# A change to a kernel

A Trainium2 kernel in raw Bass. Each change is traced through the code before it is run; then its result is given, and at the end why.

## The inputs

From the reference program:

~~~python
D_MODEL = 1024
BATCH = 1
SEQ = 256
DEPTH = 2
HEAD_DIM = 64
Q_BLOCK = 128
NSA_HEADS = 8
NSA_KV_HEADS = 2
CMP_LEN = 32
CMP_STRIDE = 16
CMP_HIDDEN = 256
SLC_LEN = 64
SLC_TOPN = 16
NSA_WINDOW = 512
FORCE_SCORE = 1e4
SB_HEADS = 4
SWA_HEADS = 4
SWA_KV_HEADS = 2
SWA_WINDOW = 128
NUM_BUCKETS = 32
MAX_DISTANCE = 128
N_BIAS_HEADS = NSA_HEADS + SWA_HEADS
D_FF = 2816
NORM_EPS = 1e-6
NEG_INF = -1e30
N_BRANCHES = 3
SPLIT_SIZES = (
    NSA_HEADS * HEAD_DIM,
    NSA_KV_HEADS * HEAD_DIM, NSA_KV_HEADS * HEAD_DIM,
    NSA_KV_HEADS * HEAD_DIM, NSA_KV_HEADS * HEAD_DIM,
    NSA_KV_HEADS * HEAD_DIM, NSA_KV_HEADS * HEAD_DIM,
    3 * NSA_HEADS,
    SB_HEADS * HEAD_DIM, SB_HEADS * HEAD_DIM, SB_HEADS * HEAD_DIM,
    SWA_HEADS * HEAD_DIM, SWA_KV_HEADS * HEAD_DIM, SWA_KV_HEADS * HEAD_DIM,
    N_BRANCHES * D_MODEL,
)
D_IN = sum(SPLIT_SIZES)
SPLIT_POINTS = tuple(int(p) for p in np.cumsum(SPLIT_SIZES)[:-1])
GRID_W = 64
CTX_LEN = 256
EPS = 1e-6
def setup_inputs(seed=0):
    out = dict(first_inputs(seed))
    for name, value in second_inputs(seed + 1).items():
        if name != "x":
            out[name + "_2"] = value
    return out
def setup_inputs(seed=0):
    import zlib
    import numpy as np
    out = dict(_drawn_inputs(seed))
    spreads = {}
    factors = {'ffn1_norm': 3.906,
     'mix_norm': 3.49,
     'nsa_q_norm': 8.0,
     'nsa_k_norm': 8.0,
     'swa_q_norm': 8.0,
     'swa_k_norm': 8.0,
     'swa_sinks': 62.592,
     'ffn2_norm': 4.733,
     'norm_mix_g_2': 4.305,
     'norm_mlp_g_2': 25.041,
     'hy_conv_b_2': 4.547,
     'attn_sink_2': 8.0,
     'final_g_2': 20.576,
     'ret_log_rate_2': 27.712,
     'od_w_in_2': 8.0,
     'od_w_out_2': 8.0}
    for name, (base, spread) in spreads.items():
        noise = np.random.default_rng([zlib.crc32(name.encode()), seed]).standard_normal(out[name].shape)
        drawn = base * np.exp(spread * noise) if base else spread * noise
        out[name] = jnp.asarray(drawn.astype(out[name].dtype))
    for name, factor in factors.items():
        out[name] = (out[name] * factor).astype(out[name].dtype)
    return out
~~~

## The kernel

This version passes the check below. Parts that the changes do not touch are left out, as marked.

~~~python
import concourse.bass as bass
from concourse import mybir
from contextlib import ExitStack
import numpy as np
F32 = mybir.dt.float32
F32R = mybir.dt.float32r
ALU = mybir.AluOpType
ACT = mybir.ActivationFunctionType
AX = mybir.AxisListType
NEG = -1e30
EPS = 1e-6
MARKS = []
DEBUG = None
DBG_NC = None
class Queue:
    def __init__(self, sem):
        self.sem, self.items, self.n, self.seen = sem, [], 0, {}
    def wait(self, *after):
        for token in after:
            if isinstance(token, list):
                self.wait(*token)
            elif token is not None and self.seen.get(token[0].name, 0) < token[1]:
                self.seen[token[0].name] = token[1]
                self.items.append((None, token))
    def put(self, instruction, *after):
        self.wait(*after)
        self.items.append((instruction, None))
    def op(self, instruction, *after):
        self.wait(*after)
        self.n += 1
        self.items.append((instruction, (self.sem, 1)))
        return (self.sem, self.n)
    def dma(self, instruction, sem, *after):
        self.wait(*after)
        self.items.append((instruction, (sem[0], 16)))
        sem[1] += 16
        return (sem[0], sem[1])
    def last(self):
        return (self.sem, self.n)
    def run(self, eng):
        for instruction, token in self.items:
# ... lines 42 to 116 left out
LOW = AHEAD * (2048 + 4096) + 8192
HIGH = 53200 - LOW
def build(nc, t, out):
    ctx = ExitStack()
    with ctx:
        plain, rounded = [], []
        for i, n in enumerate((LOW, HIGH)):
            at = (nc.sbuf_base + 31) // 32 * 32
            plain.append(ctx.enter_context(nc.sbuf_tensor(f"plain{i}", [128, n], F32)))
            rounded.append(nc.alloc_sbuf_tensor_at(f"rounded{i}", [128, n], F32R, offset=at))
        mem = dict(f=plain, r=rounded,
                   banks=[ctx.enter_context(nc.psum_tensor(f"bank{i}", [128, 512], F32)) for i in range(8)],
                   flat=nc.dram_tensor("bias_rows", [12, 128 * 512], F32, kind="Internal"))
        sems = {}
        def sem(name):
            if name not in sems:
                sems[name] = ctx.enter_context(nc.semaphore(name))
            return sems[name]
        order = program(t, out, mem, sem, None)[1]
        queues, _ = program(t, out, mem, sem, order)
        block = ctx.enter_context(nc.Block())
        @block.sync
        def _(eng):
            queues["sp"].run(eng)
        @block.tensor
        def _(eng):
            queues["pe"].run(eng)
        @block.scalar
        def _(eng):
            queues["act"].run(eng)
        @block.vector
        def _(eng):
            queues["dve"].run(eng)
        @block.gpsimd
        def _(eng):
            queues["pool"].run(eng)
def program(t, out, mem, sem, order):
    queues = {n: Queue(sem(f"s_{n}")) for n in ("pe", "act", "dve", "pool", "sp")}
    pe, act, dve, pool, sp = (queues[n] for n in ("pe", "act", "dve", "pool", "sp"))
    MARKS.clear()
    def dump(name, ap, n):
        if DEBUG is not None and order is not None:
# ... lines 159 to 163 left out
            tk = load(d, ap, [sem("dbg_" + name), 0], [q.last() for q in (pe, act, dve, pool)])
            for q in (pe, act, dve, pool, sp):
                q.wait(tk)
    def mark(name):
        MARKS.append((name, sum(1 for x in pe.items if x[0])))
        if DEBUG is not None and order is not None and not name.startswith("  "):
            fence()
# ... lines 171 to 173 left out
            tk = load(d.rearrange("p (c n) -> p c n", c=8)[:, :, 0:w_], X[:, :, 0:w_], [sem("dbg_" + name), 0], [q.last() for q in (pe, act, dve, pool)])
            for q in (pe, act, dve, pool, sp):
                q.wait(tk)
    banks, flat = mem["banks"], mem["flat"]
# ... lines 178 to 183 left out
    def seen(o, n):
        return split_words(o, n).bitcast(F32)
    RAW, SPLIT, HS = 0, AHEAD * 2048, AHEAD * (2048 + 4096)
    top, END = [LOW], LOW + HIGH
    def take(n):
        a = words(top[0], n)
        top[0] += n
        assert top[0] <= END, top[0]
        return a
    def take_split(n):
        o = top[0]
        take(2 * n)
        return seen(o, n), split_words(o, n), split_words(o + n, n)
    def grid(_t, **kw):
        (k, v), = kw.items()
        return _t.rearrange(f"p ({k} n) -> p {k} n", **{k: v})
    turn = [0]
    freed = [None] * 8
    def bank():
        i = turn[0] % 7
        turn[0] += 1
        return banks[i], i, freed[i]
    slot_sem = [[sem(f"s_raw{i}"), 0] for i in range(AHEAD)]
    raw_free, split_free = [None] * AHEAD, [None] * AHEAD
    taken, plan, loaded, emitted, done, held = [0], [], [0], [0], set(), [False]
    units = {}
    lows = [dve]
    def load_raw(m):
        parts, width, kind = order[m]
        i = m % AHEAD
        raw = words(RAW + 2048 * i, width)
        for lo, hi, off, n, k, src in parts:
            dst = raw[lo:hi, off:off + n]
            if callable(k):
                dst = k(dst)
            elif k > 1:
                dst = dst.rearrange("p (k n) -> p k n", k=k)
            units[m] = sp.dma(lambda e, dst=dst, src=src: e.dma_start(dst, src), slot_sem[i], raw_free[i])
    def split_raw(m):
        parts, width, kind = order[m]
        if kind == "raw":
            return
        i, ready = m % AHEAD, units[m]
        raw, o = words(RAW + 2048 * i, width), SPLIT + 4096 * i
        for a, n in ((0, width // 2), (width // 2, width - width // 2)):
            k1 = a_copy(split_words(o + a, n), raw[:, a:a + n], ready, split_free[i])
            k2 = tt(lows[0], split_words(o + 2048 + a, n), raw[:, a:a + n], seen(o + a, n), ALU.subtract, k1, ready,
                    split_free[i])
        raw_free[i] = units[m] = [k1, k2]
    def bring_more():
        while order is not None:
            m, n = loaded[0], emitted[0]
            if m < len(order) and (m < AHEAD or (m - AHEAD in done if order[m - AHEAD][2] == "raw" else m - AHEAD < n)):
                load_raw(m)
                loaded[0] += 1
            elif n < m and (n < AHEAD or n - AHEAD in done) and not held[0]:
                split_raw(n)
                emitted[0] += 1
            else:
                return
    def hold():
        held[0] = True
    class Unit:
        def __init__(self, parts, width, kind="split"):
            held[0] = False
            bring_more()
            self.m, self.kind = taken[0], kind
            taken[0] += 1
            plan.append((parts, width, kind))
            self.i = self.m % AHEAD
            if order is not None:
                self.ready = units[self.m]
            else:
                self.ready = None
            self.width = width
            self.raw = words(RAW + 2048 * self.i, width)
        def part(self, k, c0, n=128):
            o = SPLIT + 4096 * self.i + k * self.cols + c0
            return split_words(o, n), split_words(o + 2048, n)
        def free(self, token):
# ... lines 264 to 268 left out
            bring_more()
    def gather(k, *parts, kind="split"):
        cols = sum(p[1] for p in parts)
        lots, at = [], 0
        for src, n in parts:
            lots.append((0, 128, 0, k * cols,
                         lambda d, at=at, n=n: d.rearrange("p (k n) -> p k n", k=k)[:, :, at:at + n],
                         src.rearrange("(k p) n -> p k n", p=128)))
            at += n
# ... lines 278 to 280 left out
    def unit(w, k0, k, c0, n, kind="split"):
# ... lines 282 to 285 left out
    def fence():
        tokens = [q.last() for q in (pe, act, dve, pool)]
        for q in (pe, act, dve, pool):
            q.wait(tokens)
        return tokens
    def mms(steps, *after):
        pe.wait(*after)
        for s in steps[:-1]:
            pe.put(lambda e, s=s: e.matmul(s[0], s[1], s[2], start=s[3], stop=s[4]), *s[5:])
        s = steps[-1]
        return pe.op(lambda e: e.matmul(s[0], s[1], s[2], start=s[3], stop=s[4]), *s[5:])
    def accumulate(dst, pairs, *after, first=True, last=True):
        n = len(pairs)
        return mms([(dst, p[0], p[1], first and i == 0, last and i == n - 1) + tuple(p[2:])
                    for i, p in enumerate(pairs)], *after)
    def split_sum(dst, pairs, *after, first=True, last=True):
# ... lines 302 to 304 left out
        return accumulate(dst, flat_, *after, first=first, last=last)
    def split_sums(tiles, *after):
        n = len(tiles[0][1])
        pe.wait(*after)
        for i in range(n):
            for dst, pairs in tiles:
                k = split_sum(dst, pairs[i:i + 1], first=i == 0, last=i == n - 1)
        return k
    def transposes(steps, *after):
        pe.wait(*after)
# ... lines 315 to 318 left out
    def a_act(o, i, f, *after, bias=0.0, scale=1.0, accum=None):
        if accum is None:
            return act.op(lambda e: e.activation(o, i, f, bias=bias, scale=scale), *after)
        return act.op(lambda e: e.activation(o, i, f, bias=bias, scale=scale, accum_out=accum), *after)
    def a_copy(o, i, *after, scale=1.0):
        return act.op(lambda e: e.activation(o, i, ACT.Copy, scale=scale), *after)
    def tt(q, o, a, b, op, *after):
        return q.op(lambda e: e.tensor_tensor(o, a, b, op), *after)
    def ts(q, o, a, s1, s2, op0, op1, *after):
        if op1 is None:
            return q.op(lambda e: e.tensor_scalar(o, a, s1, None, op0), *after)
        return q.op(lambda e: e.tensor_scalar(o, a, s1, s2, op0, op1), *after)
# ... lines 331 to 334 left out
    def d_copy(o, a, *after):
        return dve.op(lambda e: e.tensor_copy(o, a), *after)
    def load(dst, src, s, *after):
        return sp.dma(lambda e: e.dma_start(dst, src), s, *after)
    def split(hi_f, hi, lo, src, *after, q=None):
        k = a_copy(hi, src, *after)
        return [k, tt(q or dve, lo, src, hi_f, ALU.subtract, k, *after)]
    def rsqrt(r, m, tmp, *after):
        k = a_act(r, m, ACT.Sqrt, *after, bias=epsc)
# ... lines 344 to 346 left out
        k = ts(dve, tmp, tmp, -0.5, 1.5, ALU.mult, ALU.add, k)
# ... lines 348 to 350 left out
    strict, valid0 = base[:, 256:384], base[:, 384:385]
    sbmask = base[:, 385:769]
    ones, ones1024, ones512 = take(128), take(128), take(128)
    cols = take(360)
    sinks, asinks, lrate = take(8), take(8), take(8)
    epsc, onec, spare, nsinks, nasinks = take(1), take(1), take(1), take(8), take(8)
    relx = take(12)
    MODS = [grid(take(96), c=48) for _ in range(2)]
    GM = [grid(take(32), c=16) for _ in range(2)]
    adaA, adaB = take_split(160)[1:]
    X = grid(take(4096), c=8)
    rstd, sqs, sqt, ntmp = [None], [None], [None, None], [None, None]
    def scratch(n):
        rstd[0] = take(n)
        sqt[0], sqt[1] = take(n), take(n)
        ntmp[0], ntmp[1] = take(n), take(n)
        sqs[0] = ntmp[0]
        return top[0]
    BASE = top[0]
    PHASE = scratch(256)
    HSf = seen(HS, 8192).rearrange("p (a c n) -> p a c n", a=2, c=8)
    HSr = split_words(HS, 8192).rearrange("p (a c n) -> p a c n", a=2, c=8)
    def hx(k, lo, hi):
        return HSr[:, 0, k, lo:hi], HSr[:, 1, k, lo:hi]
    s_c = [sem("s_const"), 0]
    s_row = [sem("s_rows"), 0]
# ... lines 377 to 393 stand in the diff
        return a.rearrange("l (c p) -> (l c) p", p=128)
    def rows1(a):
        return a.rearrange("(c p) -> c p", p=128)
    at = 0
    for name, n in (("ffn1_norm", 16), ("mix_norm", 16), ("ffn2_norm", 16), ("norm_mix_g_2", 16),
                    ("norm_mlp_g_2", 16), ("final_g_2", 8), ("hy_conv_b_2", 12), ("hy_bias_2", 4),
                    ("c_2", 8), ("c_ctx_2", 8)):
        a = t[name]
        vec(0, at, name, rows1(a) if len(a.shape) == 1 else rowsof(a), n)
        at += n
    vec(1, 0, "ada_b_2", rowsof(t["ada_b_2"]), 96)
    vec(2, 0, "conv_w", t["hy_conv_w_2"].rearrange("a k (c p) -> (a k c) p", p=128), 36)
    at = 36
    vec(2, at, "cmp_pos", t["nsa_cmp_pos"].rearrange("l (m r) d -> (l m) (r d)", r=2), 32)
    at += 32
    for name in ("nsa_q_norm", "swa_q_norm", "nsa_k_norm", "swa_k_norm", "hy_freq_2", "hy_b1_2", "hy_b2_2"):
        place[name] = 240 + at
        n = t[name].shape[0]
        for half in range(2):
            row(R[2][at:at + n, half * 64:half * 64 + 64], t[name], s_vec[2])
        at += n
    nrows = [120, 96, at]
    row(sinks, t["swa_sinks"].rearrange("l h -> (l h)").partition_broadcast(128), s_row)
    row(asinks, t["attn_sink_2"].rearrange("l h -> (l h)").partition_broadcast(128), s_row)
# ... lines 418 to 429 stand in the diff
    k3 = pool.op(lambda e: e.memset(ones512, 1.0 / 512))
    k4 = pool.op(lambda e: e.memset(epsc, EPS))
    k5 = pool.op(lambda e: e.memset(relx[32:33, :], 1.0), k4)
    pool.op(lambda e: e.memset(onec, 1.0), k5)
# ... lines 434 to 476 stand in the diff
        for h in range(12):
            lhs = relb[h % 4]
            k = pool.op(lambda e, lhs=lhs, h=h: e.tensor_copy(lhs[0:33, :], relx[0:33, h:h + 1].to_broadcast([33, 128])),
                        row_tok, k5, rb_free[h % 4])
            b, i, fr = bank()
            half = 0 if h < 8 else 512
            k = mms([(b[:, :], lhs[0:33, :], onehot[0:33, half:half + 512], True, True)], k, row_tok, fr)
            rb_free[h % 4] = k
            freed[i] = k = a_copy(rrow[h % 4], b[:, :], k, flat_tok[h % 4])
            dst = flat[h, :].rearrange("(p n) -> p n", n=512)
            flat_tok[h % 4] = act.dma(lambda e, dst=dst, h=h: e.dma_start(dst, rrow[h % 4]), s_flat[h % 4], k)
            if h % 4 == 3:
                yield
# ... lines 490 to 496 stand in the diff
            self.lo, self.hi, self.c = lo, hi, 0
            self.sq, self.acc = scratch_ or ([v[:, 0:hi - lo] for v in sqt], sqs[0][:, 0:hi - lo])
            self.free, self.sum = [None, sums_done[0]], None
        def add(self, token):
            c = self.c
            s, acc = self.sq[c % 2], self.acc
            k = a_act(s, X[:, c, self.lo:self.hi], ACT.Square, token, self.free[c % 2])
            if c == 1:
                a_act(spare, epsc, ACT.Sqrt)
            if c == 0:
                self.free[0] = self.sum = pool.op(lambda e: e.tensor_copy(acc, s), k, sums_done[0])
            elif c < 7:
                self.free[c % 2] = self.sum = tt(pool, acc, acc, s, ALU.add, k, self.sum)
            else:
                self.k = k
            self.c += 1
        def flush(self):
            b = banks[7][:, self.lo:self.hi]
            mms([(b, ones1024, self.acc, True, False)], self.sum, freed[7])
            self.k = mms([(b, ones1024, self.sq[1], False, True)], self.k)
            return self.k
        def finish(self):
            return root(self.lo, self.hi, self.flush())
    def root(lo, hi, *after):
        r = rstd[0][:, lo:hi]
        freed[7] = k = a_act(r, banks[7][:, lo:hi], ACT.Sqrt, *after, bias=epsc)
        sums_done[0] = k = recip(r, r, k)
        return k
    class Pair:
        def __init__(self, a, b):
            self.a, self.b, self.lo, self.hi = a, b, 0, 512
        def finish(self):
            return root(0, 512, self.b.flush(), self.a.flush())
    class Context:
        def __init__(self):
            top[0] = PHASE + 22 * 512 + 1024
            self.cin = grid(take(2048), c=2)
            self.st = Stats(256, 512, ([take(256), take(256)], take(256)))
            f = [q.last() for q in (pe, act, dve, pool)]
            self.tok = load(self.cin, t["ctx_2"].rearrange("b (c p) d -> p (b c) d", p=128), s_x, f)
# ... lines 537 to 552 stand in the diff
        r = rstd[0]
        n = st.hi - st.lo
        res = []
        tf = [None, None]
        for c in range(8):
            tmp = ntmp[c % 2][:, 0:n]
            hi_f, hi, lo = HSf[:, 0, c, 0:n], HSr[:, 0, c, 0:n], HSr[:, 1, c, 0:n]
            kk = []
            for s in range(n // 256):
                ss = slice(256 * s, 256 * s + 256)
                kk.append(stt(tmp[:, ss], X[:, c, ss], w(c, s), r[:, ss], ALU.mult, ALU.mult, k, tf[c % 2]))
            if shift is None:
                kk = split(hi_f, hi, lo, tmp, kk, q=pool if c % 2 else dve)
            else:
                ka = [a_act(hi[:, 256 * s:256 * s + 256], tmp[:, 256 * s:256 * s + 256], ACT.Identity, kk[s],
                            bias=shift(c, s)) for s in range(n // 256)]
                kk = ka + [stt(lo[:, 256 * s:256 * s + 256], tmp[:, 256 * s:256 * s + 256], shift(c, s),
                               hi_f[:, 256 * s:256 * s + 256], ALU.add, ALU.subtract, ka[s]) for s in range(n // 256)]
            tf[c % 2] = kk
            res.append(kk)
        sums_done[0] = tf
        return res
    def ffn(l, name, st, filler=None):
        mark(f"{name}{l}")
        wg, wu, wd = (t[f"{name}_w_{n}"][l] for n in ("gate", "up", "down"))
        top[0] = PHASE
        hf, hr, lr = (grid(a, c=22) for a in take_split(22 * 256))
        sg = grid(take(4 * 256), c=4)
        hk = rms(st, lambda c, s: col(f"{name}_norm", l * 8 + c))
        sgf = [None] * 4
        hidk = [None] * 22
        for blk in range(11):
            g = unit(wg, 0, 8, blk * 256, 256)
            bs = [bank(), bank()]
            tiles = [(bs[j][0][:, 0:256], [(g.part(k, j * 128), hx(k, 0, 256), hk[k]) for k in range(8)])
# ... lines 588 to 594 left out
            if filler is not None:
                next(filler, None)
            u = unit(wu, 0, 8, blk * 256, 256)
            for j in range(2):
                b, i, fr = bs[j]
                c = blk * 2 + j
                k = split_sum(b[:, 256:512], [(u.part(k, j * 128), hx(k, 0, 256)) for k in range(8)], u.ready)
                s = c % 4
                ka = a_act(sg[:, s, :], b[:, 0:256], ACT.Silu, k, sgf[s])
                freed[i] = kd = tt(dve, sg[:, s, :], sg[:, s, :], b[:, 256:512], ALU.mult, ka)
                sgf[s] = hidk[c] = split(hf[:, c, :], hr[:, c, :], lr[:, c, :], sg[:, s, :], kd)
            u.free(k)
            if filler is not None:
                next(filler, None)
        st = Stats(0, 256)
        for blk in range(4):
            bs = [bank(), bank()]
            for k0, kn in ((0, 8), (8, 8), (16, 6)):
                u = unit(wd, k0, kn, blk * 256, 256)
                for j in range(2):
                    k = split_sum(bs[j][0][:, 0:256],
                                  [(u.part(kk, j * 128), (hr[:, k0 + kk, :], lr[:, k0 + kk, :]), hidk[k0 + kk])
                                   for kk in range(kn)], bs[j][2], u.ready, first=k0 == 0, last=k0 == 16)
                    if k0 == 16:
                        b, i, fr = bs[j]
                        o = blk * 2 + j
                        freed[i] = ko = stt(X[:, o, 0:256], b[:, 0:256], 0.5, X[:, o, 0:256], ALU.mult, ALU.add, k)
# ... lines 622 to 625 left out
                if filler is not None and not (blk == 3 and k0 == 16):
                    next(filler, None)
        if filler is not None:
            assert next(filler, None) is None
        return st
    def ada(l):
        mods, gm = MODS[l], GM[l]
        tmp = [take(256), take(256)]
        tf = [None, None]
        rest = None
        for blk in range(25):
            todo = rest
            if blk < 24:
                u = unit(t["ada_w_2"][l], 0, 8, blk * 256, 256)
                b, i, fr = bank()
                pairs = []
                for k in range(8):
                    wh, wl = u.part(k, 0, 256)
                    pairs += [(adaA[:, 4 * k:4 * k + 128], wh), (adaB[:, 4 * k:4 * k + 128], wl)]
                k = accumulate(b[:, 0:256], pairs, fr, u.ready)
                ka = a_copy(tmp[blk % 2][0:4, :], b[0:4, 0:256], k, tf[blk % 2])
                u.free(k)
                rest = (blk, b, i, ka)
            if todo is not None:
                n, b, i, k = todo
                s = n % 2
                tf[s] = k = transposes([(b[:, 256 + 4 * j:260 + 4 * j], tmp[s][0:4, j * 128:j * 128 + 128])
                                        for j in range(2)], k)
                v = b[:, 256:264].rearrange("p (j a) -> p j a", j=2)
                o = mods[:, 2 * n:2 * n + 2, :]
                bias = col("ada_b_2", l * 48 + 2 * n, 2).unsqueeze(2).to_broadcast([128, 2, 2])
                k = tt(dve, o, v[:, :, 0:2], bias, ALU.add, k)
                freed[i] = k = tt(dve, o, o, v[:, :, 2:4], ALU.add, k)
            yield
        stt(gm[:, 0:8, :], mods[:, 8:16, :], 1.0,
            col("norm_mix_g_2", l * 8, 8).unsqueeze(2).to_broadcast([128, 8, 2]), ALU.add, ALU.mult, k)
        stt(gm[:, 8:16, :], mods[:, 32:40, :], 1.0,
            col("norm_mlp_g_2", l * 8, 8).unsqueeze(2).to_broadcast([128, 8, 2]), ALU.add, ALU.mult, k)
    def softmax(v, nb, n, sb, st, k, bias, nsink=None, factor=None, ftok=None, bank_i=None, rq=None):
        nm, rs, es = st[:, 0, 0:nb], st[:, 1, 0:nb], st[:, 2, 0:nb]
        src = v
        if bias is not None:
            if rq is None:
# ... lines 669 to 674 left out
            src = sb
        k = dve.op(lambda e: e.tensor_reduce(nm, src, AX.X, ALU.max, negate=True), k)
        if nsink is not None:
            k = tt(dve, nm, nm, nsink, ALU.min, k)
        kx = k
        for j in range(nb):
            k = a_act(sb[:, j, :], src[:, j, :], ACT.Exp, kx, bias=nm[:, j:j + 1], accum=rs[:, j:j + 1])
        if bias is None:
            freed[bank_i] = k
        if nsink is not None:
            k2 = tt(dve, es, nm, nsink, ALU.subtract, kx)
            k2 = a_act(es, es, ACT.Exp, k2)
            k = tt(dve, rs, rs, es, ALU.add, k, k2)
        k = recip(rs, rs, k)
        if factor is not None:
            k = tt(dve, rs, rs, factor, ALU.mult, k, ftok)
        for j in range(nb):
            kk = ts(dve, sb[:, j, :], sb[:, j, :], rs[:, j:j + 1], None, ALU.mult, None, k)
        return kk
    def attend(jobs, fill):
        P = [take(512) for _ in range(2)]
        PT = [take(512) for _ in range(2)]
        ST = [grid(take(16), c=4) for _ in range(2)]
        pf, ptf = [None] * 2, [None] * 2
        out_bank = [None]
        def first(u, s):
            b, i, fr = bank()
            k = mms(u["scores"](b), fr, u.get("after"))
            v = grid(b[:, 0:u["nb"] * u["n"]], c=u["nb"])
            sb = grid(P[s][:, 0:u["nb"] * u["n"]], c=u["nb"])
            dve.wait(pf[s])
            act.wait(pf[s])
# ... lines 707 to 709 left out
        def second(u):
# ... lines 711 to 715 left out
            freed[i] = u["tk"] = a_copy(PT[s][:, 0:n * 128], b[:, 0:n * 128], k, ptf[s])
        def third(u):
# ... lines 718 to 721 left out
            ptf[s] = k = mms(u["values"](b, PT[s]), u["tk"], fr, u.get("vafter"))
            if u["close"] is not None:
                freed[i] = u["close"](b, k)
        n = len(jobs)
        for i in range(n + 2):
            if i < n:
                first(jobs[i], i % 2)
# ... lines 729 to 734 left out
    def mixer(l, st):
        mark(f"mix{l}")
        top[0] = PHASE
# ... lines 738 to 754 left out
        pct = X[:, :, 256:512].rearrange("p h (i n) -> p h i n", i=2)
        SB = [[T[:, 768 * e + 384 * a:768 * e + 384 * a + 384] for a in range(2)] for e in range(2)]
        hn = [take(512), take(512)]
        hnt = take(512)
        MARK = top[0]
# ... lines 760 to 762 left out
        hk = rms(st, lambda c, s: col("mix_norm", l * 8 + c))
# ... lines 764 to 770 left out
        def headnorm(dst, b, i, n, k, wcol, res):
# ... lines 772 to 774 left out
            ka = a_act(sq_, b[:, 0:n], ACT.Square, k, hnf[s])
# ... lines 776 to 784 left out
        def queries(dst, b, i, k, wcol, x, res):
# ... lines 786 to 788 left out
            ka = a_act(sq_, b[:, :], ACT.Square, k, hnf[s])
# ... lines 790 to 799 left out
        def project(u, js, fr, b, first=True):
# ... lines 801 to 817 left out
        def stick():
            sbf = [None] * 2
            for j in range(2):
                k, k1, k2, k3 = {}, {}, {}, {}
# ... lines 822 to 829 left out
                for e in range(2):
                    L = SB[e][0]
# ... lines 832 to 848 left out
                for e in range(2):
                    lo, L, h = 64 * e, SB[e][0], 2 * j + e
# ... lines 851 to 863 left out
        for e, (dst, x) in enumerate(((sq, 0.125), (sk, 1.0))):
# ... lines 865 to 882 left out
        b, i, fr = bank()
# ... lines 884 to 890 left out
        for kv in range(2):
# ... lines 892 to 896 left out
            for g in range(2):
                for par in range(2):
                    lo = par * 64
# ... lines 900 to 909 left out
        b, i, fr = bank()
# ... lines 911 to 915 left out
        b, i, fr = bank()
# ... lines 917 to 936 left out
        for _ in sticks:
# ... lines 938 to 943 left out
        b, i, fr = bank()
        k = project(u, (0,), fr, b)
        gT = hn[0][0:24, 0:256]
        freed[i] = gk = a_act(gT, b[0:24, 0:256], ACT.Sigmoid, k, hnf[0])
        u.free(k)
        compress(1, "v", 0)
        b, i, fr = bank()
        k = transposes([(b[:, tile * 24:tile * 24 + 24], gT[:, tile * 128:tile * 128 + 128]) for tile in range(2)], gk, fr)
        freed[i] = hnf[0] = gk = d_copy(gates, grid(b[:, 0:48], c=2), k)
# ... lines 953 to 976 left out
        b, i, fr = bank()
# ... lines 978 to 982 left out
        b, i, fr = bank()
# ... lines 984 to 987 left out
        freed[i] = vck = a_copy(vc[0:15, :, :], grid(b[0:15, 0:128], c=2), k)
# ... lines 989 to 1057 left out
        for g in range(2):
            for i_ in range(2):
# ... lines 1060 to 1075 left out
                lo = 128 * (1 - i_)
# ... lines 1077 to 1082 left out
        top[0] = MARK
        lows[0] = pool
        act.wait(pe.last(), dve.last())
        dve.wait(act.last(), pe.last())
# ... lines 1087 to 1094 left out
        for _ in gates_left:
# ... lines 1096 to 1099 left out
        for q in (act, dve, pool):
            q.wait(done_)
# ... lines 1102 to 1107 left out
        top[0] = PHASE
# ... lines 1109 to 1142 left out
        st = Stats(0, 256)
# ... lines 1144 to 1170 left out
    def mlp(l, st, seqs):
        mark(f"mlp{l}")
        top[0] = PHASE2
        n = 256 * seqs
        part = 32 // seqs
# ... lines 1176 to 1179 left out
        st = Stats(0, n)
# ... lines 1181 to 1218 left out
    def even(st):
        mark("even")
        top[0] = BASE
        assert scratch(512) == PHASE2
        hk = modnorm(st, 0, 0)
        top[0] = PHASE2
# ... lines 1225 to 1251 left out
        def rope(j, b, i, k, dst, sc):
            r, tb = CU[j % 2][:, 0:256], CU[j % 2][:, 256:512]
            ka = a_copy(r, b[:, 0:256], k, cuf[j % 2], scale=sc)
# ... lines 1255 to 1280 left out
        b, i, fr = bank()
# ... lines 1282 to 1285 left out
        for half in range(2):
            b, i, fr = bank()
            for tile in range(2):
                tok = (half * 2 + tile) * 128
# ... lines 1290 to 1386 left out
        def taps():
# ... lines 1388 to 1390 left out
            act.wait(f)
            dve.wait(f)
# ... lines 1393 to 1399 left out
            for tile in range(2):
                for d in range(2):
# ... lines 1402 to 1404 left out
                    ka = a_act(tw[d], dec[:, d, :], ACT.Exp, k0, tf[d], scale=ex[:, tile:tile + 1])
# ... lines 1406 to 1445 left out
        for _ in beside:
# ... lines 1447 to 1450 left out
        for q_ in (act, dve, pool):
            q_.wait(f)
        top[0] = keep_at
# ... lines 1454 to 1467 left out
        for s in range(2):
            for kc_ in range(2):
                Z = Zf[kc_]
# ... lines 1471 to 1480 left out
                k3 = tt(dve, yim, Z[:, 1, :], hre, ALU.mult)
                k2 = tt(dve, tmpw, Z[:, 0, :], him, ALU.mult, k1)
                zff[kc_] = yk[s] = tt(dve, yim, yim, tmpw, ALU.subtract, k3, k2)
        for s in range(2):
            ss = slice(s * 256, s * 256 + 256)
            for j in range(4):
                b, i, fr = bank()
                js = slice(j * 128, j * 128 + 128)
                k = accumulate(b[:, 0:256], [(Yf[s][:, kc_, js], cmT[:, kc_, :]) for kc_ in range(2)]
                               + [(Yf[s][:, 2 + kc_, js], smT[:, kc_, :]) for kc_ in range(2)], fr, yk[s])
                freed[i] = k = stt(z[:, j, ss], z[:, j, ss], col("hy_bias_2", j), b[:, 0:256], ALU.mult, ALU.add, k, zk)
                k = tt(dve, z[:, j, ss], z[:, j, ss], x0[:, j, ss], ALU.mult, k)
                yhk.append(split(Yhf[:, j, ss], Yhr[:, j, ss], Yhl[:, j, ss], z[:, j, ss], k))
        mark("  out")
        for q_ in (act, dve, pool):
            q_.wait(pe.last())
        wo = t["ev_w_out_2"][0]
        st = Stats(0, 512)
        for blk in range(4):
            cs = slice(blk * 256, blk * 256 + 256)
# ... lines 1501 to 1507 left out
            tiles = [(bs[j][0][:, :], [(u.part(4 + k, j * 128), (Yar[:, k, :], Yal[:, k, :]), kept) for k in range(4)]
                      + [(u.part(k, j * 128), (Yhr[:, k, :], Yhl[:, k, :]), yhk) for k in range(4)]) for j in range(2)]
# ... lines 1510 to 1522 left out
    def odd(st):
        mark("odd")
        top[0] = PHASE2
# ... lines 1526 to 1531 left out
        qd = [grid(take(512), c=2) for _ in range(2)]
        kd = [grid(take(1024), c=2) for _ in range(2)]
        V = grid(take(2048), c=4)
        G = [grid(take(1024), c=4) for _ in range(2)]
        Ds = [take(512) for _ in range(2)]
        A = grid(take(1024), c=4)
        Yf = grid(seen(HS, 4096), c=16)
# ... lines 1539 to 1545 left out
        o_tok = load(CO, t["c_odd"], s_ph[0], f)
# ... lines 1547 to 1550 left out
        act.wait(pool.last())
        dve.wait(act.last(), pool.last())
        pool.wait(act.last(), dve.last())
        for h in range(4):
            act.wait(rot, pv, gated)
            dve.wait(sc)
            u = unit(w, 0, 8, 1024 + h * 256, 256)
            bs = [bank(), bank()]
            k = split_sums([(bs[c][0][:, :], [(u.part(k, c * 128), hx(k, 0, 512), hk[k]) for k in range(8)])
                            for c in range(2)], bs[0][2], bs[1][2], u.ready)
            for c in range(2):
                b, i, fr = bs[c]
                freed[i] = kb = a_copy(kr[:, c, :], b[:, :], k, scale=1.0 / 16)
# ... lines 1564 to 1566 left out
            for c in range(2):
                k = split_sum(b[:, c * 256:c * 256 + 256], [(u.part(k, c * 128), hx(k, 0, 256), hk[k]) for k in range(8)],
                              fr, u.ready)
            freed[i] = ka = a_copy(qr, grid(b[:, :], c=2), k)
            u.free(k)
            dks = []
            for d in range(2):
                dk = a_act(Ds[d], dist[d], ACT.Exp, o_tok, dused[d], scale=lrate[:, d * 4 + h:d * 4 + h + 1])
# ... lines 1575 to 1577 left out
            for d in range(2):
                co, si = cs_[d]
                for src, dst, n, kk in ((qr, qd[d], 256, ka), (kr, kd[d], 512, kb)):
                    k1 = tt(dve, dst[:, 0, :], src[:, 0, :], co[:, 0:n], ALU.mult, kk, o_tok)
                    k2 = tt(dve, tr[:, 0:n], src[:, 1, :], si[:, 0:n], ALU.mult, dve.last())
                    k1 = tt(dve, dst[:, 0, :], dst[:, 0, :], tr[:, 0:n], ALU.subtract, k1, k2)
                    k2 = tt(dve, dst[:, 1, :], src[:, 1, :], co[:, 0:n], ALU.mult)
                    k1 = tt(dve, tr[:, 0:n], src[:, 0, :], si[:, 0:n], ALU.mult, k1)
                    k1 = tt(dve, dst[:, 1, :], dst[:, 1, :], tr[:, 0:n], ALU.add, k1, k2)
# ... lines 1587 to 1589 left out
            for half in range(2):
                u = unit(w, 0, 8, 2048 + h * 512 + half * 256, 256)
                for t2 in range(2):
                    b, i, fr = bank()
                    for tile in range(2):
                        tok = (2 * t2 + tile) * 128
                        k = split_sum(b[:, tile * 256:tile * 256 + 256],
                                      [(hx(k, tok, tok + 128), u.part(k, 0, 256)) for k in range(8)], fr, u.ready)
                    freed[i] = kk = a_copy(V[:, 2 * t2:2 * t2 + 2, half * 256:half * 256 + 256], grid(b[:, :], c=2), k)
# ... lines 1599 to 1601 left out
            def gate_units():
                for d in range(2):
                    for half in range(2):
                        u = unit(w, 0, 8, 4096 + d * 2048 + h * 512 + half * 256, 256)
                        b, i, fr = bank()
                        for e_ in range(2):
                            k = split_sum(b[:, e_ * 256:e_ * 256 + 256],
                                          [(u.part(k, e_ * 128), hx(k, 0, 256)) for k in range(8)], fr, u.ready)
                        freed[i] = kk = a_act(G[d][:, 2 * half:2 * half + 2, :], grid(b[:, :], c=2), ACT.Silu, k)
                        u.free(k)
                        sk[d].append(kk)
                        yield
            gu = gate_units()
            for d in range(2):
                D, dk = Ds[d], dks[d]
                half_tile = 1 - d
                only = slice(128 * half_tile, 128 * half_tile + 128)
                pvf = pv
                ak = []
                for pair_ in range(2):
                    b, i, fr = bank()
                    for e_ in range(2):
                        jt = pair_ * 2 + e_
                        isl = only if jt == half_tile else slice(0, 256)
                        k = accumulate(b[:, e_ * 256 + isl.start:e_ * 256 + isl.stop],
                                       [(kd[d][:, c, jt * 128:jt * 128 + 128], qd[d][:, c, isl]) for c in range(2)], fr, rk[d])
                    for e_ in range(2):
                        jt = pair_ * 2 + e_
                        isl = only if jt == half_tile else slice(0, 256)
# ... lines 1631 to 1641 left out
                if h == 3 and d == 1:
                    next(gu, None)
                    yk = [split(Yf[:, c:c + 4, :], Yr[:, c:c + 4, :], Yl[:, c:c + 4, :], Y[:, c:c + 4, :], gated, pe.last(), q=pool)
                          for c in (0, 4, 8)]
                ob = []
                for c2 in range(2):
                    b, i, fr = bank()
                    for e_ in range(2):
                        c = c2 * 2 + e_
                        o = b[:, e_ * 256:e_ * 256 + 256]
                        cs = slice(c * 128, c * 128 + 128)
                        full = [jt for jt in range(4) if jt != half_tile]
                        st_ = [(o, V[:, jt, cs], A[:, jt, :], x == 0, False) for x, jt in enumerate(full)]
                        st_.append((o[:, only], V[:, half_tile, cs], A[:, half_tile, only], False, True))
                        pv = k = mms(st_, fr, ak, vk)
                    k2 = a_act(sqb[:, c2 * 2:c2 * 2 + 2, :], grid(b[:, :], c=2), ACT.Square, k, gated)
# ... lines 1658 to 1662 left out
                k = mms([(b[:, 0:256], ones512, sqb[:, 0, :], True, True)], fr, k2)
                freed[i] = kr_ = a_act(rs, b[:, 0:256], ACT.Sqrt, k, dve.last(), bias=epsc)
                kr_ = recip(rs, rs, kr_)
                def tail(d=d, h=h, ob=ob, kr_=kr_, k=k, last=gated):
                    for c2 in range(2):
# ... lines 1668 to 1674 left out
                        if d == 0:
                            kp = tt(pool, yv, o, g, ALU.mult, k2, sk[d])
                        else:
                            kp = tt(q, o, o, g, ALU.mult, k2, sk[d])
                            kp = tt(q, yv, yv, o, ALU.add, kp, last)
                        if h == 3 and d == 1:
                            c = 12 + c2 * 2
                            yk.append(split(Yf[:, c:c + 2, :], Yr[:, c:c + 2, :], Yl[:, c:c + 2, :], yv, kp))
                    return kp
                if d == 1:
                    gated = tail()
        mark("  out")
        yk = [yk[0]] * 4 + [yk[1]] * 4 + [yk[2]] * 4 + [yk[3]] * 2 + [yk[4]] * 2
        for q in (act, pool):
            q.wait(dve.last(), pool.last())
        st = Stats(0, 256)
        for blk in range(4):
            bs = [bank(), bank()]
            for k0 in range(0, 16, 8):
                u = unit(t["od_w_out_2"][0], k0, 8, blk * 256, 256)
                for j in range(2):
                    b, i, fr = bs[j]
                    k = split_sum(b[:, 0:256], [(u.part(kk, j * 128), (Yr[:, k0 + kk, :], Yl[:, k0 + kk, :]), yk[k0 + kk])
                                                for kk in range(8)], fr, u.ready, first=k0 == 0, last=k0 == 8)
                    if k0 == 8:
                        freed[i] = ko = residual(b, k, blk * 2 + j, 1, 0, 1)
                        st.add(ko)
                if blk == 3 and k0 == 8:
                    hold()
                u.free(k)
# ... lines 1705 to 1713 stand in the diff
        context = Context() if l == 1 else None
        st = ffn(l, "ffn2", st, context.steps() if l == 1 else None)
    st = even(Pair(st, context.st))
    st = mlp(0, st, 2)
    st = odd(st)
    st = mlp(1, st, 1)
    mark("final")
    fence()
    k = st.finish()
    top[0] = PHASE2
    O = grid(take(2048), c=2)
    F = grid(take(2048), c=8)
    fk = [stt(F[:, c, :], X[:, c, 0:256], col("final_g_2", c), rstd[0][:, 0:256], ALU.mult, ALU.mult, k) for c in range(8)]
    s_out = [sem("s_out"), 0]
    for tile in range(2):
        ks = []
        for g in range(2):
            b, i, fr = bank()
            k = transposes([(b[:, j * 128:j * 128 + 128], F[:, 4 * g + j, tile * 128:tile * 128 + 128]) for j in range(4)],
                           fr, fk)
            freed[i] = k = (a_copy if g else d_copy)(O[:, tile, g * 512:g * 512 + 512], b[:, :], k)
            ks.append(k)
        o_tok = load(out[0, tile * 128:tile * 128 + 128, :], O[:, tile, :], s_out, ks)
    sp.wait(o_tok)
    return queues, plan
def kernel(**inputs):
    import numpy as _np
    import concourse.bacc as _bacc
    from concourse import mybir as _mybir
    from concourse.bass_utils import run_bass_kernel_spmd as _run
# ... lines 1744 to 1755 left out
~~~

## The check

Each version is built for the chip and then run in the instruction-level simulator with its race detector on. The run must end, and the outputs must be finite and agree with the reference within bounds. A version can fail by a data race, a semaphore race, a deadlock, NaN or inf, wrong values, a read of memory that it has not written, or a refusal by the build. The simulator fills memory that was never written with NaN and refuses most reads of bytes that still belong to an earlier tile.

## Change 1, to the kernel above

~~~diff
--- before.py
+++ after.py
@@ -377,17 +377,30 @@
     s_x = [sem("s_x"), 0]
     s_flat = [[sem(f"s_flat{i}"), 0] for i in range(4)]
     s_ph = [[sem(f"s_phase{i}"), 0] for i in range(2)]
+    setup_at = top[0]
+    top[0] = PHASE + 22 * 512 + 1024 + 512
+    onehot = take(1024)
+    relb = [take(128) for _ in range(4)]
+    rrow = [take(512) for _ in range(4)]
     R = [take(128) for _ in range(3)]
+    cc = grid(take(16), c=8)
+    zero = take(160)
+    CH = top[0]
+    ch = take_split(16)
+    top[0] = setup_at
     place = {}
-    def row(dst, src, s):
-        return act.dma(lambda e: e.dma_start(dst, src), s)
+    def row(dst, src, s, q=sp):
+        return q.dma(lambda e: e.dma_start(dst, src), s)
     s_vec = [[sem(f"s_vec{i}"), 0] for i in range(3)]
     def vec(tile, at, name, src, n):
         place[name] = tile * 120 + at
-        return row(R[tile][at:at + n, :], src, s_vec[tile])
+        return row(R[tile][at:at + n, :], src, s_vec[tile], act if tile == 0 else sp)
     c_tok = load(base, t["c_base"], s_c)
     xin = grid(take(2048), c=2)
-    x_tok = load(xin, t["x"].rearrange("b (c p) d -> p (b c) d", p=128), s_x)
+    xsq = grid(take(2048), c=8)
+    s_x1 = [sem("s_x1"), 0]
+    x_tok = [load(xin[:, i:i + 1, :], t["x"][:, i * 128:i * 128 + 128, :].rearrange("b p d -> p b d"), s)
+             for i, s in enumerate((s_x, s_x1))]
     hold()
     bring_more()
     def rowsof(a):
@@ -418,12 +431,6 @@
     row(lrate, t["ret_log_rate_2"].rearrange("l a h -> (l a h)").partition_broadcast(128), s_row)
     row(relx[0:32, :], t["rel_bias"], s_row)
     vec_tok = [(v[0], v[1]) for v in s_vec]
-    setup_end = top[0]
-    top[0] = PHASE + 22 * 512 + 1024 + 512
-    onehot = take(1024)
-    relb = [take(128) for _ in range(4)]
-    rrow = [take(512) for _ in range(4)]
-    top[0] = setup_end
     row_tok = row(onehot[0:33, :], t["c_onehot"], s_row)
     k1 = pool.op(lambda e: e.memset(ones, 1.0))
     k2 = pool.op(lambda e: e.memset(ones1024, 1.0 / 1024))
@@ -434,43 +441,58 @@
     def col(name, i=0, n=1):
         j = place[name] + i
         return cols[:, j:j + n]
-    for r in range(3):
+    kz = pool.op(lambda e: e.memset(zero, 0.0))
+    def columns(r):
         b, i, fr = bank()
         k = transposes([(b[:, 0:nrows[r]], R[r][0:nrows[r], :])], c_tok, vec_tok[r], fr)
         freed[i] = k = d_copy(cols[:, r * 120:r * 120 + nrows[r]], b[:, 0:nrows[r]], k)
-    k = ts(dve, col("nsa_q_norm", 0, 4), col("nsa_q_norm", 0, 4), 0.125, None, ALU.mult, None, k)
-    ts(dve, nsinks, sinks, -1.0, None, ALU.mult, None, row_tok)
-    ts(dve, nasinks, asinks, -1.0, None, ALU.mult, None)
-    ka = a_act(lrate, lrate, ACT.Exp, row_tok)
-    ts(dve, lrate, lrate, -1.0, None, ALU.mult, None, ka)
-    cc = grid(take(16), c=8)
-    ka = a_act(cc[:, :, 0], col("c_2", 0, 8), ACT.Silu, k)
-    ka = a_act(cc[:, :, 1], col("c_ctx_2", 0, 8), ACT.Silu)
-    zero = take(160)
-    kp = pool.op(lambda e: e.memset(zero, 0.0))
-    kz = a_copy(adaA, zero, kp)
-    kz = a_copy(adaB, zero, kp)
-    ch = take_split(16)
-    A4 = adaA[:, 0:32].rearrange("p (k a) -> p k a", a=4)
-    B4 = adaB[:, 0:32].rearrange("p (k a) -> p k a", a=4)
-    ka = split(*ch, cc.rearrange("p k a -> p (k a)"), ka)
-    chf, clf = (grid(seen(top[0] - 32 + 16 * a, 16), c=8) for a in range(2))
-    a_copy(A4[:, :, 0:2], chf, ka, kz)
-    a_copy(A4[:, :, 2:4], clf)
-    a_copy(B4[:, :, 0:2], chf)
-    def turn_in(src, o, *after):
+        return k
+    def turn_in(src, o, toks, squares=None):
         for tile in range(2):
             for g in range(2):
                 b, i, fr = bank()
                 k = transposes([(b[:, j * 128:j * 128 + 128], src[:, tile, (4 * g + j) * 128:(4 * g + j + 1) * 128])
-                                for j in range(4)], fr, *after)
-                dst = X[:, 4 * g:4 * g + 4, o + tile * 128:o + tile * 128 + 128]
-                freed[i] = (a_copy if g else d_copy)(dst, grid(b[:, :], c=4), k)
-                yield
-    for _ in turn_in(xin, 0, c_tok, x_tok):
-        pass
-    held[0] = False
-    bring_more()
+                                for j in range(4)], fr, toks[tile])
+                part = (slice(4 * g, 4 * g + 4), slice(o + tile * 128, o + tile * 128 + 128))
+                if squares is None:
+                    freed[i] = (a_copy if g else d_copy)(X[:, part[0], part[1]], grid(b[:, :], c=4), k)
+                else:
+                    kq = a_act(squares[:, part[0], tile * 128:tile * 128 + 128], grid(b[:, :], c=4), ACT.Square, k)
+                    freed[i] = [kq, d_copy(X[:, part[0], part[1]], grid(b[:, :], c=4), k)]
+                yield freed[i]
+    pe.wait(c_tok)
+    first = []
+    for n, k in enumerate(turn_in(xin, 0, x_tok, xsq)):
+        first.append(k[0])
+        if n % 2:
+            tile = slice(n // 2 * 128, n // 2 * 128 + 128)
+            first = [mms([(banks[7][:, tile], ones1024, xsq[:, c, tile], c == 0, c == 7) for c in range(8)], k3, first)]
+    a_act(spare, epsc, ACT.Sqrt, k4)
+    columns(0)
+    if order is not None:
+        split_raw(0)
+        emitted[0] = 1
+    def prepare():
+        ka = a_act(lrate, lrate, ACT.Exp, row_tok)
+        columns(1)
+        k = columns(2)
+        k = ts(dve, col("nsa_q_norm", 0, 4), col("nsa_q_norm", 0, 4), 0.125, None, ALU.mult, None, k)
+        ts(dve, nsinks, sinks, -1.0, None, ALU.mult, None, row_tok)
+        ts(dve, nasinks, asinks, -1.0, None, ALU.mult, None)
+        ts(dve, lrate, lrate, -1.0, None, ALU.mult, None, ka)
+        ka = a_act(cc[:, :, 0], col("c_2", 0, 8), ACT.Silu, k)
+        ka = a_act(cc[:, :, 1], col("c_ctx_2", 0, 8), ACT.Silu)
+        a_copy(adaA, zero, kz)
+        k = a_copy(adaB, zero)
+        A4 = adaA[:, 0:32].rearrange("p (k a) -> p k a", a=4)
+        B4 = adaB[:, 0:32].rearrange("p (k a) -> p k a", a=4)
+        ka = split(*ch, cc.rearrange("p k a -> p (k a)"), ka)
+        chf, clf = (grid(seen(CH + 16 * a, 16), c=8) for a in range(2))
+        a_copy(A4[:, :, 0:2], chf, ka, k)
+        a_copy(A4[:, :, 2:4], clf)
+        k = a_copy(B4[:, :, 0:2], chf)
+        pe.wait(k)
+        yield
     flat_tok = [None] * 4
     def relative():
         rb_free = [None] * 4
@@ -490,7 +512,6 @@
     def chain(*steps):
         for g in steps:
             yield from g
-    fence()
     sums_done = [None]
     class Stats:
         def __init__(self, lo, hi, scratch_=None):
@@ -537,16 +558,16 @@
         def steps(self):
             for _ in range(3):
                 yield
-            yield from turn_in(self.cin, 256, self.tok)
+            yield from turn_in(self.cin, 256, [self.tok] * 2)
             k = [act.last(), dve.last()]
             for c in range(8):
                 self.st.add(k)
                 yield
-    def stats_now(lo, hi, *after):
-        st = Stats(lo, hi)
-        for c in range(8):
-            st.add(list(after))
-        return st
+    class Known:
+        def __init__(self, lo, hi, k):
+            self.lo, self.hi, self.k = lo, hi, k
+        def finish(self):
+            return root(self.lo, self.hi, self.k)
     def rms(st, w, shift=None):
         fence()
         k = st.finish()
@@ -1705,9 +1726,9 @@
         return st
     SQT2 = BASE + 512
     PHASE2 = BASE + 5 * 512
-    st = stats_now(0, 256)
+    st = Known(0, 256, first)
     for l in range(2):
-        st = ffn(l, "ffn1", st, chain(relative(), ada(l)) if l == 0 else ada(l))
+        st = ffn(l, "ffn1", st, chain(prepare(), relative(), ada(l)) if l == 0 else ada(l))
         for q in (pe, act, dve, pool):
             q.wait(flat_tok)
         st = mixer(l, st)
~~~

### Trace

1. The hunks in order.
- Hunk 1: `R`, `cc`, `zero` and `ch` move to the region at `PHASE + 22*512 + 1024 + 512`, where `onehot`, `relb` and `rrow` already lay. `row` defaults to the sp queue, with `R[0]` rows on act. `xsq` (2048 words) is added. The x load splits into two DMAs on `s_x` and `s_x1`.
- Hunk 2: the old allocation of `onehot`, `relb` and `rrow` is removed.
- Hunk 3: `columns(r)`, a new `turn_in` with `squares` (ScalarE Square and DVE copy out of one bank), ones-matmuls into `banks[7]`, a manual `split_raw(0)`, and the deferred generator `prepare()`.
- Hunk 4: the `fence()` after set-up is removed.
- Hunk 5: `Context` passes `[self.tok] * 2`; `Known` replaces `stats_now`.
- Hunk 6: the first `ffn` takes `Known(0, 256, first)` and chains `prepare()` ahead of `relative()` and `ada(0)`.

2. Space in hunk 1. The high region holds 1024 + 512 + 2048 + 384 + 16 + 160 + 32 = 4176 words from PHASE + 12800. It grows by 592 words against the old 3584. `ffn` uses 22*512 + 1024 = 12288 words and `ada`'s `tmp` another 512, ending at PHASE + 12800 exactly, so neither reaches `onehot`. `xin` sits at PHASE to PHASE + 2048 and `xsq` at PHASE + 2048 to + 4096, under `hf`. Their readers run before the `fence()` that opens `rms`, and `hf` is written only after it. `seen(CH + 16*a, 16)` names the same words as the old `top[0] - 32 + 16*a`. The value of AHEAD is left out, so the total against END cannot be formed.

3. The x loads. Each DMA has its own semaphore: `x_tok = [(s_x, 16), (s_x1, 16)]`. `turn_in` waits on `toks[tile]` inside `transposes`, so tile 1 waits for `s_x1 >= 16`. The identity comes through `pe.wait(c_tok)`, queued before the first transpose. `Context` later raises `s_x` to 32 after waiting on all compute queues, as the counter list gives. The row loads moved to sp are waited for only at full counts: `row_tok` is the last token on `s_row`, and `vec_tok` is taken after every `s_vec` load. These close.

4. The new `turn_in` branch, first trip. `turn` is 0, because `columns` has not run yet, so the bank is `banks[0]`, with tile 0 and g 0. The four transposes end with pe token k = (s_pe, 1). Then:
`kq = a_act(squares[...], grid(b[:, :], c=4), ACT.Square, k)` on act waits `s_pe >= 1` and reads all 512 columns and 128 partitions of `banks[0]`.
`d_copy(X[...], grid(b[:, :], c=4), k)` on dve waits `s_pe >= 1` and reads the same 512 columns and 128 partitions.
Does anything order these two reads? `d_copy` gets only `k` as its `after`; `kq` is put into the list `freed[i]` beside it and is never passed to the copy. The act queue holds only the `R[0]` DMAs before this Square. The printed dve queue holds nothing before this copy. Both instructions are released by the same increment of `s_pe`.

5. Is a read beside a read harmless? The Trainium skill, "PSUM — Partial Sum Buffer", states that two different engines on the same bank and quadrant at once raise a collision error, and that a ScalarE read against a VectorE read is included, with colliding readers mostly getting wrong data. In the old code each bank had one reader, `(a_copy if g else d_copy)`. Now every bank has two unordered readers on two engines. Trips 2, 3 and 4 repeat it on `banks[1]`, `banks[2]` and `banks[3]` with their own pe tokens. On the last trip the act queue has seen only pe tokens, and the dve queue likewise, and none of these pe tokens follows either read of that trip, so no earlier wait orders the two either. This is a PSUM bank conflict between ScalarE and VectorE on all four quadrants, unordered on every schedule.

6. The matmuls into `banks[7]`. At n = 0, `first = [kq0]`. At n = 1, `first = [kq0, kq1]` and the group writes `banks[7][:, 0:128]` from `xsq[:, c, 0:128]`, c = 0..7, which trips 1 and 2 wrote (chunks 0:4 and 4:8). At n = 3, `first = [mm0, kq2, kq3]` and the group writes columns 128:256. `ones1024` is written by `k2`; the wait is on `k3`, a later count of the same pool semaphore, so `s_pool >= 3` means three memsets have completed. The second group's `start=True` clears the written-bits of the whole bank, but the same skill page says that clears bits and not data, and group one has finished accumulating. `root(0, 256, first)` then reads both halves after the fence. That holds.

7. `a_act(spare, epsc, ACT.Sqrt, k4)` waits for the memset of `epsc`. `columns(0)` takes `banks[4]`, with `freed[4]` None, waits `vec_tok[0]`, and has a single reader, `d_copy`. It covers `ffn1_norm`, `c_2` and `c_ctx_2` (places 0 to 119), which `rms` and `prepare` read after the fence.

8. `split_raw(0)` by hand. After `hold(); bring_more()` units 0 to AHEAD−1 are loaded and `units[0]` is a DMA token. The manual split sets `emitted[0] = 1`. The first `Unit` clears `held` and `bring_more` goes on from n = 1, loading unit AHEAD once `m - AHEAD < n`, with `raw_free[0]` set. The bookkeeping agrees.

9. The removed `fence()`. It ordered the set-up against `stats_now`, which is gone. The first consumer is now `rms`, whose first line is `fence()`, followed by `st.finish()`. The waits are restored there.

10. `prepare()` runs at the first `next(filler)` in block 0. `lrate` Exp waits `row_tok`; the negation waits `ka`. `columns(1)` and `columns(2)` wait their `vec_tok` and `fr`. The Silu on `c_2` waits the dve token `k`. `a_copy(adaA, zero, kz)` waits for the memset. `split(*ch, ..., ka)` waits on the last Silu. The A4 copy waits `ka` and the adaB token, which counts past the adaA copy; the later act copies sit behind those waits. `pe.wait(k)` orders `ada`'s matmuls after the final B4 copy. `ada` reads `ada_b_2` on dve many instructions after `columns(1)`, and `k` of `columns(2)`, a later count, was waited for by the scaling `ts`.

11. Filler count. The `ffn` offers 11*2 + 11 = 33 calls, then one more in the assert. The chain yields 1 + 3 + 25 = 29 times, up from 28, so `ada` finishes by call 30. A bare `yield` gives None, so the assert holds. In `Context.steps`, `yield from turn_in` now yields tokens on calls 4 to 7 only; the assert's call meets an exhausted generator.

12. Weighing. Steps 3 and 6 to 11 close on printed lines, and so does step 2 but for the total against END. Steps 4 and 5 leave one fault: the Square on ScalarE and the copy on VectorE read the same PSUM bank after the same pe token with no wait between them, starting on `banks[0]` at the very beginning of the kernel. It is present on every schedule and comes before any other new access. The version should fail as a data race, a PSUM bank conflict.

Verdict before the run: it fails with a data race (chance of passing: 10 in 100).

### Result

The version failed with a data race.

~~~text
PsumBankConflict: PSUM bank conflict (core 0): Activation READ(bank0) and the earlier DVE READ(bank0) both use PSUM bank 0, partitions 0-31, and nothing orders them: the earlier instruction is DVE instruction #1 and engine Activation is only synchronized with DVE instructions through #0.
Prior Instruction I-23946 : DVE TensorCopy wait:S[s_pe]>=1 out=[dt.float32@plain1_set+2144:[[26576, 128], [512, 4], [1, 128]]] in=[dt.float32@bank0_set:[[512, 128], [1, 512]]]  update:S[s_dve]++1
Current Instruction I-20245 : ACT Activation wait:S[s_pe]>=1 out=[dt.float32@plain1_set+9568:[[26576, 128], [256, 4], [1, 128]]] in=[dt.float32@bank0_set:[[512, 128], [1, 512]], 0, 1, 0] func=ActivationFunctionType.Square  update:S[s_act]++1
~~~

## Trying a fix

Steps 4 and 5 found this fault. The prior instruction, `s_dve` 1, is the first `d_copy`; the current one is the first Square. Both wait only `s_pe` 1 and read all of `bank0`. One reader has to wait for the other; the copy suits, since `kq` already exists there.

~~~diff
--- before.py
+++ after.py
@@ -459,5 +459,5 @@
                 else:
                     kq = a_act(squares[:, part[0], tile * 128:tile * 128 + 128], grid(b[:, :], c=4), ACT.Square, k)
-                    freed[i] = [kq, d_copy(X[:, part[0], part[1]], grid(b[:, :], c=4), k)]
+                    freed[i] = [kq, d_copy(X[:, part[0], part[1]], grid(b[:, :], c=4), kq)]
                 yield freed[i]
     pe.wait(c_tok)
~~~

The copy now waits for the Square's completion, and the Square waits for the transposes, so the two reads of each of the four banks are ordered. No count, token order or space changes, and act waits for nothing on dve here, so no cycle forms. The other `turn_in` branch has one reader per bank. What remains is a second fault behind the first, in the deferred `prepare()` or the removed `fence()`; the printed waits there appear complete. Chance of passing: 88 in 100.

The patched version passed the check.

The run confirms that passing `kq` to `d_copy` removes the conflict and that no second fault stood behind it in the simulator; the patched version was not run on a chip. The patch cures the fault, and gives up the overlap of the two reads of one bank, which the rule forbids.

## Why change 1 failed

The Trainium skill, "PSUM — Partial Sum Buffer", decides it: ScalarE and VectorE may not access one bank and quadrant at once, even when both only read. Before the change, `(a_copy if g else d_copy)` gave each bank a single reader. A run on a chip can go wrong whenever the two reads overlap in time: that page reports status 1004 and that colliding readers mostly get wrong data. The failing version was not run on a chip.

The trace in hindsight. Steps 4 and 5 decided it, and the message confirms them. Step 4's first token, (s_pe, 1), rested on the left-out body of `transposes`; the message bears it out. Step 2 left the total against END open for want of AHEAD; the build succeeded, which settles it. Step 12 goes too far where it says that the conflict comes before any other new access: the split x loads are new too, and the transposes of tile 0 already wait for the first of them.

To carry over. When a change adds an access to a PSUM bank from another engine, a read included, in a quadrant that the first engine also uses, check that some chain of waits orders the two accesses. Passing one reader's token to the other does this; a second reader can also read an SBUF copy instead. A wait on the producer shared by both does not order two reads of one bank.
